# A change to a kernel

A Trainium2 kernel in raw Bass. Each change is traced through the code before it is run; then its result is given, and at the end why.

## The inputs

From the reference program:

~~~python
D_MODEL = 1024
BATCH = 1
SEQ = 2048
DEPTH = 1
RET_HEADS = 4
RET_DK = 128
RET_DV = 128
RET_WIDTH = RET_HEADS * RET_DV
RET_CHUNK = 128
ATT_HEADS = 8
ATT_KV_HEADS = 2
ATT_HEAD_DIM = 64
ATT_WIDTH = ATT_HEADS * ATT_HEAD_DIM
ATT_KV_WIDTH = ATT_KV_HEADS * ATT_HEAD_DIM
WINDOW = 128
ATT_BLOCK = 128
D_MIX = RET_WIDTH + ATT_WIDTH
SPLIT_SIZES = (RET_HEADS * RET_DK, RET_HEADS * RET_DK, RET_WIDTH, RET_WIDTH,
               ATT_WIDTH, ATT_KV_WIDTH, ATT_KV_WIDTH, ATT_WIDTH)
IN_COLS = sum(SPLIT_SIZES)
EPS = 1e-6
NEG_BIG = -1e30
kernel_name = "hymba_retention_swa_sink_sandwich"
_drawn_inputs = setup_inputs
def setup_inputs(seed: int = 0) -> dict:
    key = jax.random.key(seed)
    ks = jax.random.split(key, 7)
    x = jax.random.normal(ks[0], (BATCH, SEQ, D_MODEL), jnp.float32)
    g_pre = 1.0 + 0.02 * jax.random.normal(ks[1], (D_MODEL,), jnp.float32)
    w_in = jax.random.normal(ks[2], (D_MODEL, IN_COLS), jnp.float32) * D_MODEL ** -0.5
    sinks = 0.5 * jax.random.normal(ks[3], (ATT_HEADS,), jnp.float32)
    w_out = jax.random.normal(ks[4], (D_MIX, D_MODEL), jnp.float32) * D_MIX ** -0.5
    g_post = 1.0 + 0.02 * jax.random.normal(ks[5], (D_MODEL,), jnp.float32)
    return {"x": x, "g_pre": g_pre, "w_in": w_in, "sinks": sinks,
            "w_out": w_out, "g_post": g_post}
def setup_inputs(seed=0):
    import zlib
    import numpy as np
    out = dict(_drawn_inputs(seed))
    spreads = {}
    factors = {'sinks': 3.831, 'g_post': 3.816}
    for name, (base, spread) in spreads.items():
        noise = np.random.default_rng([zlib.crc32(name.encode()), seed]).standard_normal(out[name].shape)
        drawn = base * np.exp(spread * noise) if base else spread * noise
        out[name] = __import__('jax').numpy.asarray(drawn.astype(out[name].dtype))
    for name, factor in factors.items():
        out[name] = (out[name] * factor).astype(out[name].dtype)
    return out
~~~

## The kernel

This version passes the check below. Parts that the changes do not touch are left out, as marked.

~~~python
from contextlib import ExitStack
import concourse.bass as bass
from concourse import mybir
F32 = mybir.dt.float32
F32R = mybir.dt.float32r
ALU = mybir.AluOpType
ACT = mybir.ActivationFunctionType
P = 128
SEQ = 2048
DM = 1024
KT = DM // P
SEC = 512
HALF = 1024
HEADS = 4
CHUNKS = HALF // P
PER_SEC = SEC // P
TILES = SEQ // P
EPS = 1e-6
NEG = -1e30
KEYS = 2 * P
COL = {"rq": 0, "rk": 512, "rv": 1024, "rg": 1536, "aq": 2048, "ak": 2560, "av": 2688, "ag": 2816}
A_UNITS = [("aq", 0), ("rg", 0), ("ag", 0), ("aq", 1), ("rg", 1), ("ag", 1)]
B_UNITS = [("rk", 0), ("rv", 0), ("rq", 0), ("rk", 1), ("rv", 1), ("rq", 1)]
K_UNITS = [("ak", 0), ("av", 0), ("ak", 1), ("av", 1)]
GROUPS = {"A": ["aq", "rg", "ag"], "B": ["rk", "rv", "rq"], "K": ["ak", "av"]}
HALF_GROUPS = 3 + 2 + 6 * HEADS - 3
# ... lines 27 to 35 stand in the diff
    eng.wait_ge(sem, count)
class Phase:
    def __init__(self, kind, t, j):
        self.kind, self.t, self.j = kind, t, j
        self.p = 4 * t + j
        self.groups = GROUPS[kind]
        self.n = len(self.groups)
        first = isinstance(j, int) and j == 0 and kind == "B"
        base = {"A": 5, "B": 0 if first else 2, "K": 3}[kind] + HALF_GROUPS * t
        steps = 0 if kind == "K" or first else j
# ... lines 46 to 51 left out
def nth(p, sec):
    return 2 * p + sec + 1
def hybrid_layer(nc, x, g_pre, w_in, sinks, w_out, g_post, consts, mix, out):
    ctx = ExitStack()
    with ctx:
        def sb(name, shape, dt=F32):
            return ctx.enter_context(nc.sbuf_tensor(name, shape, dt))
        def sem(name):
            return ctx.enter_context(nc.semaphore(name))
        cst = sb("cst", [P, C_ALL])
        ident = sb("ident", [P, P])
# ... lines 63 to 69 left out
        rv_t = sb("rv_t", [P, HALF])
        rq_t = sb("rq_t", [P, HALF])
        aq_s = sb("aq_s", [P, 2, HALF], F32R)
        gate = {"rg": sb("rgate", [P, HALF]), "ag": sb("agate", [P, HALF])}
        k_nat, v_nat, p_ret = [gain[:, 2 * P * i:2 * P * (i + 1)].rearrange("p (a n) -> p a n", a=2)
                               for i in range(3)]
        state = gain[:, 6 * P:7 * P]
        state_all = sb("state_all", [P, HEADS, P])
        o_ret = sb("o_ret", [P, CHUNKS, P])
        ak_s = sb("ak_s", [P, 2, (CHUNKS + 1) * P], F32R)
# ... lines 80 to 88 stand in the diff
        sink = sb("sink", [P, 2])
        bn = sb("bn", [P, CHUNKS, 6])
        mv = sb("mv", [P, CHUNKS, 2])
        zvar = sb("zvar", [P, CHUNKS])
        rvar = sb("rvar", [P, CHUNKS])
        rscale = sb("rscale", [P, CHUNKS])
# ... lines 95 to 102 stand in the diff
        credit = sb("credit", [P, 4])
        ticket = sb("ticket", [P, 1])
        proj = [ctx.enter_context(nc.psum_tensor(f"proj{i}", [P, SEC], F32)) for i in range(2)]
        ps_a, ps_b, ps_c, ps_d, ps_e, ps_f = [
            ctx.enter_context(nc.psum_tensor(f"ps_{i}", [P, SEC], F32)) for i in "abcdef"]
        const_in = sem("const_in")
        gain_in = sem("gain_in")
        ident_made = sem("ident_made")
        halves_made = sem("halves_made")
        x_in = [sem(f"x_in{i}") for i in range(4)]
# ... lines 113 to 118 left out
        x_lo = sem("x_lo")
# ... lines 120 to 127 left out
        tanh_done = {k: sem(f"tanh_{k}") for k in ("rg", "ag")}
        gated = {k: sem(f"gated_{k}") for k in ("rg", "ag")}
# ... lines 130 to 145 left out
        rvar_ready = sem("rvar_ready")
        scale_ready = sem("scale_ready")
        o_normed = sem("o_normed")
        ret_turned = sem("ret_turned")
        combined = {k: sem(f"combined_{k}") for k in ("rg", "ag")}
        stored = {k: [sem(f"stored_{k}{i}") for i in range(2)] for k in ("rg", "ag")}
        att_consts = sem("att_consts")
        bias_made = sem("bias_made")
        att_scored = sem("att_scored")
        att_biased = sem("att_biased")
# ... lines 156 to 166 stand in the diff
        res_in = [sem(f"res_in{i}") for i in range(4)]
        out_done = sem("out_done")
        out_squared = sem("out_squared")
        out_copied = sem("out_copied")
        out_ms = sem("out_ms")
        out_var = sem("out_var")
        out_rs = sem("out_rs")
        out_added = sem("out_added")
        out_stored = [sem(f"out_stored{i}") for i in range(2)]
        w_in_v = w_in.rearrange("(k p) c -> p k c", p=P)
# ... lines 177 to 182 stand in the diff
        mix_raw = [rk_t[:, :], rv_t[:, :]]
        out_sb = [rq_t[:, :], o_flat]
        x_junk = o_flat
        out_junk = state_all[:, :, :].rearrange("p h d -> p (h d)")
        def as_group(tile):
            return tile.rearrange("p (k n) -> p k n", n=P)
        first_raw = [wraw[:, :, :], as_group(gate["rg"][:, :]), as_group(gate["ag"][:, :])]
        head_rows = [slice(0, 64), slice(64, P)]
        def mix_split(i, part):
            return big[:, 2, part, :, P * (i % 4):P * (i % 4) + P]
# ... lines 193 to 199 left out
        def x_banks(i):
            return (ps_c, ps_d) if i < 12 and i % 2 == 0 else (ps_e, ps_f)
        out_units = [(0, 0), (1, 0), (0, 1), (1, 1)] + [(i, c) for i in range(2, TILES) for c in range(2)]
# ... lines 203 to 207 left out
        def _(sp):
            def load_w(ph, g):
# ... lines 210 to 215 left out
                if kind in ("aq", "ag"):
# ... lines 217 to 228 left out
            def store(kind, t, j, sec):
                sp.wait_ge(combined[kind], nth(4 * t + j, sec))
                tile = PER_SEC * (2 * t + sec)
                dst = mix[tile:tile + PER_SEC, :, bass.ds(n_tok[kind] + j, 1), :]
# ... lines 233 to 255 left out
            sp.dma_start(cst[:, :], consts).then_inc(const_in, 16)
# ... lines 257 to 260 left out
            for t in range(2):
# ... lines 262 to 266 left out
                if t == 1:
                    store("ag", 0, 3, 0)
                load_w(nxt, 1)
                nxt = Phase("A", t, 0)
                for g in range(3):
# ... lines 272 to 275 left out
                    if t == 1 and g == 0:
                        store("ag", 0, 3, 1)
                with sp.Fori(0, HEADS - 1) as j:
                    nxt = Phase("B", t, j + 1)
                    load_w(nxt, 0)
                    store("rg", t, j, 0)
                    load_w(nxt, 1)
                    load_w(nxt, 2)
                    store("rg", t, j, 1)
                    nxt = Phase("A", t, j + 1)
                    load_w(nxt, 0)
                    store("ag", t, j, 0)
                    load_w(nxt, 1)
                    load_w(nxt, 2)
                    store("ag", t, j, 1)
                if t == 0:
                    nxt = Phase("B", 1, 0)
                    load_w(nxt, 0)
                    store("rg", 0, 3, 0)
                    load_w(nxt, 1)
                    load_w(nxt, 2)
                    store("rg", 0, 3, 1)
# ... lines 298 to 310 left out
            def store_out(i):
                if i < TILES - 1:
# ... lines 313 to 320 left out
            sp.wait_ge(x_turned, TILES)
            for q in range(8):
                load_w_out(q)
            store("rg", 1, 3, 0)
            for sec in range(2):
                for k in ("rg", "ag"):
# ... lines 327 to 329 left out
            sp.wait_ge(ret_turned, nth(7, 1))
            sp.dma_start(gain[:, :], g_post.partition_broadcast(P)).then_inc(gain_in, 16)
            store("rg", 1, 3, 1)
# ... lines 333 to 337 left out
            for i in range(TILES):
                if i + 4 < TILES:
                    if i + 4 == TILES // 2:
                        for sec in range(2):
                            for k in ("rg", "ag"):
# ... lines 343 to 345 left out
                if i + 3 < TILES:
                    load_res(i + 3)
                if i in (1, 2):
                    store("ag", 1, 3, i - 1)
            sp.wait_ge(out_stored[0], 16 * TILES // 2)
            sp.wait_ge(out_stored[1], 16 * (TILES // 2 + 1))
        @block.gpsimd
        def _(pool):
            nc.gpsimd.memset(minus_half[:, :], -0.5).then_inc(halves_made, 1)
            nc.gpsimd.memset(ident[:, :], 0.0).then_inc(ident_made, 1)
            pool.wait_ge(ident_made, 1)
            nc.gpsimd.affine_select(out=ident[:, :], in_=ident[:, :], compare_op=ALU.not_equal, fill=1.0,
# ... lines 358 to 367 left out
            def ret_power(p, sec):
                pool.wait_ge(var_ready, nth(p, sec))
                cs = slice(PER_SEC * sec, PER_SEC * (sec + 1))
# ... lines 371 to 410 left out
            def split_w_out_low(q):
                hi, lo = w_out_parts(q)
                pool.wait_ge(w_hi, IN_GROUPS + q + 1)
                nc.gpsimd.tensor_tensor(lo, w_out_raw(q), hi, ALU.subtract).then_inc(w_ready, 1)
# ... lines 415 to 428 left out
            for i in range(TILES):
                out_power(i)
                if i + 3 < TILES:
                    split_mix_low(i + 3)
        @block.tensor
        def _(pe):
            def turn_x(i):
                pe.wait_ge(x_normed, i + 1)
                if i >= 12:
                    pe.wait_ge(x_lo, 2 * i)
                elif i >= 2:
                    pe.wait_ge(x_lo, 2 * (i - 1))
                for k in range(KT):
                    last = nc.tensor.transpose(x_banks(i)[k // 4][:, P * (k % 4):P * (k % 4) + P],
                                               xt[:, i % 4, P * k:P * (k + 1)], ident[:, :])
                last.then_inc(x_turned, 1)
            def unit_half(ph, units, s, bank_free):
# ... lines 446 to 454 left out
                bank = proj[u % 2]
                for k in range(4 * half, 4 * half + 4):
                    for wp, hp in ((0, 0), (0, 1), (1, 0)):
                        last = nc.tensor.matmul(bank[:, :], wslot[:, w, wp, k, :], big[:, h, hp, k, :],
                                                start=(k == 0 and wp + hp == 0), stop=(k == KT - 1 and wp == 1))
                if half == 1:
                    last.then_inc(unit_done, 1)
            def evacuated(kind, sec, p):
                return (gated if kind in gated else copied)[kind], nth(p, sec)
            def ret_score(p, c):
                sec, par = c // PER_SEC, slice(c * P, (c + 1) * P)
                if c % PER_SEC == 0:
                    for k in ("rk", "rv", "rq"):
                        pe.wait_ge(copied[k], nth(p, sec))
                nc.tensor.transpose(ps_a[:, 0:P], rk_t[:, par], ident[:, :])
                nc.tensor.transpose(ps_a[:, P:2 * P], rv_t[:, par], ident[:, :])
                nc.tensor.matmul(ps_b[:, 0:P], rk_t[:, par], rq_t[:, par],
                                 start=True, stop=True).then_inc(ret_scored, 1)
            def ret_sum(p, c):
                n = CHUNKS * p + c
                pe.wait_ge(kv_copied, n + 1)
                pe.wait_ge(ret_masked, n + 1)
                pe.wait_ge(state_ready, (CHUNKS + 1) * p + c + 1)
                nc.tensor.matmul(ps_c[:, P:2 * P], k_nat[:, c % 2, :], v_nat[:, c % 2, :], start=True, stop=True)
                nc.tensor.matmul(ps_c[:, 0:P], p_ret[:, c % 2, :], v_nat[:, c % 2, :], start=True, stop=False)
                nc.tensor.matmul(ps_c[:, 0:P], rq_t[:, c * P:(c + 1) * P], state[:, :],
                                 start=False, stop=True).then_inc(ret_summed, 1)
# ... lines 482 to 539 stand in the diff
                ph = Phase("A", t, j)
                for s in range(12):
                    if s == 7:
                        ret_turn(ph.p, 0)
                    if 0 <= s - 1 < CHUNKS:
                        ret_sum(ph.p, s - 1)
# ... lines 546 to 552 stand in the diff
                    u = s // 2
                    if u >= 2:
                        free = evacuated(*A_UNITS[u - 2], ph.p)
                    else:
                        free = evacuated(*B_UNITS[4 + u], ph.p)
                    unit_half(ph, A_UNITS, s, free)
            def phase_b(t, j, att_t, att_p):
                ph = Phase("B", t, j)
                for s in range(12):
                    if att_p is not None:
                        att_steps(att_p, att_t, s)
# ... lines 564 to 566 left out
                    if s in (0, 6) and isinstance(j, int) and j == 0:
                        pe.wait_ge(x_lo, 2 * PER_SEC * (2 * t + s // 6 + 1))
                    if u >= 2:
                        free = evacuated(*B_UNITS[u - 2], ph.p)
                    elif att_p is not None:
                        free = evacuated(*A_UNITS[4 + u], att_p)
# ... lines 573 to 575 left out
            def turn_v(t, sec):
                pe.wait_ge(copied["av"], nth(t, sec))
                if sec == 1:
                    pe.wait_ge(v_kept, nth(t, 0))
                for b in range(PER_SEC):
                    at = SEC * sec + P * b
                    last = nc.tensor.transpose(ps_f[:, P * b:P * (b + 1)], gate["rg"][:, at:at + P],
                                               ident[:, :])
                last.then_inc(v_turned, 1)
            def phase_k(t):
                ph = Phase("K", t, 0)
                for s in range(8):
                    if t == 0 and s < 4:
                        turn_x(8 + s)
                    if s == 5:
                        if t == 0:
                            pe.wait_ge(x_lo, 24)
# ... lines 593 to 596 left out
                pe.wait_ge(copied["ak"], nth(t, 1))
# ... lines 598 to 608 left out
            def out_half(n, half):
                i, c = out_units[n]
                bank = out_banks[n % 3]
                if half == 0:
# ... lines 613 to 616 left out
                    elif n == 2:
                        pe.wait_ge(v_kept, nth(1, 1))
# ... lines 619 to 624 left out
                for k in range(4 * half, 4 * half + 4):
                    for mp, wp in ((0, 0), (0, 1), (1, 0)):
                        last = nc.tensor.matmul(bank[:, :], mix_split(i, mp)[:, k, :],
                                                big[:, w_out_at(c), wp, k, :],
                                                start=(k == 0 and mp + wp == 0), stop=(k == KT - 1 and mp == 1))
                if half == 1:
                    last.then_inc(out_done, 1)
            for n in range(2 * TILES):
                for half in range(2):
                    if 2 * n + half < 12:
                        att_steps(7, 1, 2 * n + half)
                    out_half(n, half)
        @block.scalar
        def _(act):
            def x_square(i):
# ... lines 640 to 644 left out
                nc.scalar.activation(x_junk, xt[:, i % 4, :], ACT.Square,
                                     accum_out=xss[:, i % 2, 0:1]).then_inc(x_squared, 1)
            def x_high(i):
                b, at = (i // PER_SEC) % 3, P * (i % PER_SEC)
# ... lines 649 to 651 left out
                for h, bank in enumerate(x_banks(i)):
                    nc.scalar.copy(big[:, b, 0, 4 * h:4 * h + 4, at:at + P],
                                   bank[:, :].rearrange("p (k n) -> p k n", n=P)).then_inc(x_hi, 1)
            def first_high(g):
# ... lines 656 to 659 left out
                nc.scalar.copy(wslot[:, g, 0, :, :], first_raw[g]).then_inc(w_hi, 1)
            def split_high(ph, g, used):
                act.wait_ge(raw_in, 32 * (ph.w + g) - 32)
                act.wait_ge(unit_done, used)
                nc.scalar.copy(wslot[:, ph.slot(g), 0, :, :], wraw[:, :, :]).then_inc(w_hi, 1)
            def w_out_high(q):
# ... lines 666 to 668 left out
                nc.scalar.copy(w_out_parts(q)[0], w_out_raw(q)).then_inc(w_hi, 1)
            def mix_high(i):
# ... lines 671 to 675 left out
                nc.scalar.copy(mix_split(i, 0), mix_raw[i % 2].rearrange("p (g n) -> p g n", n=P)
# ... lines 677 to 681 left out
            def evacuate(ph, units, u):
                kind, sec = units[u]
                bank, cols = proj[u % 2], slice(SEC * sec, SEC * (sec + 1))
                act.wait_ge(unit_done, ph.u + u + 1)
                if kind in ("rg", "ag"):
                    act.wait_ge(stored[kind][sec], 16 * ph.p + 16)
                    nc.scalar.activation(gate[kind][:, cols], bank[:, :], ACT.Tanh,
                                         scale=0.5).then_inc(tanh_done[kind], 1)
                    return
                if kind == "aq":
                    for h, rows in enumerate(head_rows):
                        last = nc.scalar.activation(aq_s[rows, h, cols], bank[rows, :], ACT.Copy,
                                                    scale=0.125)
                    last.then_inc(aq_hi, 1)
                    return
                if kind == "ak":
                    cols = slice(P + SEC * sec, P + SEC * (sec + 1))
                    for h, rows in enumerate(head_rows):
                        for copy_rows in head_rows:
                            last = nc.scalar.copy(ak_s[copy_rows, h, cols], bank[rows, :])
                    last.then_inc(ak_hi, 1)
                    return
                if kind == "av":
                    act.wait_ge(stored["rg"][sec], 16 * ph.p + 16)
                dst = {"rk": rk_t, "rv": rv_t, "rq": rq_t, "av": gate["rg"]}[kind]
                nc.scalar.copy(dst[:, cols], bank[:, :]).then_inc(copied[kind], 1)
            def ret_copies(p, c):
                act.wait_ge(ret_scored, CHUNKS * p + c + 1)
# ... lines 710 to 734 stand in the diff
                for s in range(12):
                    if s >= 2 and s % 2 == 0:
                        evacuate(ph, A_UNITS, s // 2 - 1)
                    if s < CHUNKS:
                        if s == 0:
                            act.wait_ge(zeta_here, ph.p + 1)
                        ret_copies(ph.p, s)
                    if s == 0:
                        split_high(ph, 2, ph.u)
                    if s in (8, 10) and nxt is not None:
                        split_high(nxt, s // 2 - 4, ph.group_used(s // 2 - 4))
                    for step, i in extra.get(s, ()):
                        step(i)
                evacuate(ph, A_UNITS, 5)
            def phase_b(t, j, att_t, att_p):
                ph = Phase("B", t, j)
                nxt = Phase("K", t, 0) if isinstance(j, int) and j == 0 else Phase("A", t, j)
                for s in range(12):
# ... lines 753 to 759 stand in the diff
                            x_square(7)
                        if s == 1:
                            first_high(2)
                    if att_p is None and 3 <= s < 7:
                        x_square(5 + s)
                    if s == 0 and att_p is not None:
                        split_high(ph, 2, ph.u)
                    if s in (8, 10):
                        split_high(nxt, s // 2 - 4, ph.group_used(s // 2 - 4))
                evacuate(ph, B_UNITS, 5)
            def keep_v(t, sec):
                act.wait_ge(v_turned, nth(t, sec))
                nc.scalar.copy(av_n[:, 1 + PER_SEC * sec:1 + PER_SEC * (sec + 1), :],
                               ps_f[:, :].rearrange("p (b n) -> p b n", n=P)).then_inc(v_kept, 1)
            def phase_k(t):
                ph, nxt = Phase("K", t, 0), Phase("A", t, 0)
                if t == 1:
                    act.wait_ge(att_summed, 4 * CHUNKS)
                    nc.scalar.copy(ak_s[:, :, 0:P], ak_s[:, :, CHUNKS * P:(CHUNKS + 1) * P])
                    nc.scalar.copy(ak_lo[:, 0:P], ak_lo[:, CHUNKS * P:(CHUNKS + 1) * P])
                    nc.scalar.copy(av_n[:, 0, :], av_n[:, CHUNKS, :])
# ... lines 781 to 796 left out
                if t == 0:
                    act.wait_ge(x_normed, TILES)
# ... lines 799 to 817 left out
            def out_square(n):
                i, c = out_units[n]
                act.wait_ge(out_done, n + 1)
                if i >= 2 and c == 0:
                    act.wait_ge(out_ms, i - 1)
                if n >= 1:
                    act.wait_ge(out_squared, n)
                nc.scalar.activation(out_junk, out_banks[n % 3][:, :], ACT.Square,
                                     accum_out=xss[:, i % 2, c:c + 1]).then_inc(out_squared, 1)
            w_out_high(4)
            w_out_high(5)
            for n in range(2 * TILES):
# ... lines 830 to 836 stand in the diff
                        w_out_high(5 + s)
                    if s in (3, 7):
                        mix_high(2 + s // 7)
                    if half == 1 and n >= 4 and n % 2 == 0 and n // 2 + 2 < TILES:
                        mix_high(n // 2 + 2)
            out_square(2 * TILES - 1)
        @block.vector
        def _(dve):
            for i, (k, sec) in enumerate((k, sec) for k in ("rg", "ag") for sec in range(2)):
                nc.vector.memset(credit[:, i:i + 1], 0.0).then_inc(stored[k][sec], 16)
            def x_norm(i):
# ... lines 848 to 851 left out
                nc.vector.tensor_scalar(xz[:, b:b + 1], xss[:, b, 0:1], 1.0 / DM, EPS, ALU.mult,
                                        ALU.add).then_inc(x_var, 1)
                dve.wait_ge(x_rs, i + 1)
                nc.vector.scalar_tensor_tensor(out=xt[:, i % 4, :], in0=xt[:, i % 4, :],
                                               scalar=xr[:, b:b + 1], in1=gain[:, :], op0=ALU.mult,
                                               op1=ALU.mult).then_inc(x_normed, 1)
            def x_low(i):
                b, at = (i // PER_SEC) % 3, P * (i % PER_SEC)
                for h, bank in enumerate(x_banks(i)):
                    ks = slice(4 * h, 4 * h + 4)
                    dve.wait_ge(x_hi, 2 * i + h + 1)
                    nc.vector.tensor_tensor(big[:, b, 1, ks, at:at + P],
                                            bank[:, :].rearrange("p (k n) -> p k n", n=P),
                                            big[:, b, 0, ks, at:at + P], ALU.subtract).then_inc(x_lo, 1)
            def query_low(p, sec):
                cols = slice(SEC * sec, SEC * (sec + 1))
                bank = proj[A_UNITS.index(("aq", sec)) % 2]
                dve.wait_ge(aq_hi, nth(p, sec))
                for h, rows in enumerate(head_rows):
                    last = nc.vector.scalar_tensor_tensor(out=aq_s[head_rows[1 - h], h, cols], in0=bank[rows, :],
                                                          scalar=0.125, in1=aq_s[rows, h, cols],
                                                          op0=ALU.mult, op1=ALU.subtract)
                last.then_inc(copied["aq"], 1)
            def key_low(t, sec):
                cols = slice(P + SEC * sec, P + SEC * (sec + 1))
                bank = proj[K_UNITS.index(("ak", sec)) % 2]
                dve.wait_ge(ak_hi, nth(t, sec))
                for h, rows in enumerate(head_rows):
                    last = nc.vector.tensor_tensor(ak_lo[rows, cols], bank[rows, :], ak_s[rows, h, cols],
                                                   ALU.subtract)
                last.then_inc(copied["ak"], 1)
            def make_gate(kind, p, sec):
                g = gate[kind][:, SEC * sec:SEC * (sec + 1)]
                bank = proj[A_UNITS.index((kind, sec)) % 2]
                dve.wait_ge(tanh_done[kind], nth(p, sec))
                nc.vector.scalar_tensor_tensor(out=g, in0=g, scalar=1.0, in1=bank[:, :], op0=ALU.add,
                                               op1=ALU.mult).then_inc(gated[kind], 1)
            def combine(kind, p, sec):
                g = gate[kind][:, SEC * sec:SEC * (sec + 1)]
# ... lines 891 to 899 stand in the diff
                else:
                    dve.wait_ge(state_saved, HEADS)
                    nc.vector.tensor_copy(state[:, :], state_all[:, bass.ds(j, 1), :]).then_inc(state_ready, 1)
# ... lines 903 to 909 stand in the diff
                nc.vector.tensor_copy(o_ret[:, c, :], ps_c[:, 0:P]).then_inc(o_copied, 1)
                dve.wait_ge(state_ready, (CHUNKS + 1) * p + c + 1)
                nc.vector.scalar_tensor_tensor(out=state[:, :], in0=state[:, :], scalar=ca[:, H_GC:H_GC + 1],
                                               in1=ps_c[:, P:2 * P], op0=ALU.mult,
                                               op1=ALU.add).then_inc(state_ready, 1)
            def ret_stats(p, c):
                dve.wait_ge(o_copied, CHUNKS * p + c + 1)
                nc.vector.bn_stats(bn[:, c, :], o_ret[:, c, :]).then_inc(bn_done, 1)
                wait_apart(dve, bn_done, CHUNKS * p + c + 1)
                nc.vector.bn_aggr(mv[:, c, :], bn[:, c, :]).then_inc(aggr_done, 1)
            def ret_var(p, sec):
                cs = slice(PER_SEC * sec, PER_SEC * (sec + 1))
                dve.wait_ge(aggr_done, CHUNKS * p + PER_SEC * (sec + 1))
                nc.vector.tensor_scalar(zvar[:, cs], mv[:, cs, 1], ca[:, H_XI2:H_XI2 + 1], EPS, ALU.mult,
                                        ALU.add).then_inc(var_ready, 1)
            def ret_norm(p, sec):
                cs = slice(PER_SEC * sec, PER_SEC * (sec + 1))
                dve.wait_ge(rvar_ready, nth(p, sec))
                nc.vector.tensor_scalar(rscale[:, cs], rvar[:, cs], ca[:, H_XIH:H_XIH + 1], None,
                                        ALU.mult).then_inc(scale_ready, 1)
                dve.wait_ge(scale_ready, nth(p, sec))
                for c in range(PER_SEC * sec, PER_SEC * (sec + 1)):
                    last = nc.vector.tensor_scalar(o_ret[:, c, :], o_ret[:, c, :], mv[:, c, 0:1],
                                                   rscale[:, c:c + 1], ALU.subtract, ALU.mult)
# ... lines 934 to 961 stand in the diff
                dve.wait_ge(att_consts, 2 * p + 2)
                for h in range(2):
                    nc.vector.tensor_scalar(bias[:, h, :], cst[:, C_DIST:C_DIST + KEYS],
                                            cb[:, H_SLOPE + h:H_SLOPE + h + 1], None,
# ... lines 966 to 977 stand in the diff
                nc.vector.tensor_copy(ca[:, :], cst[:, bass.ds(C_HEAD + N_HEAD * j, N_HEAD)]).then_inc(ret_consts, 1)
                load_state(t, j, p)
                dve.wait_ge(ret_consts, p + 1)
                for s in range(12):
                    if s in (2, 8):
                        query_low(p, s // 8)
                    if s == 4:
                        make_gate("rg", p, 0)
                    if s == 6:
                        make_gate("ag", p, 0)
                    if s == 10:
                        make_gate("rg", p, 1)
# ... lines 990 to 999 left out
                    if s == 8:
                        ret_var(p, 1)
                        dve.wait_ge(state_ready, (CHUNKS + 1) * (p + 1))
                        combine("rg", p, 0)
# ... lines 1004 to 1007 left out
                    if s in x_tiles:
                        x_low(x_tiles[s])
                make_gate("ag", p, 1)
                combine("rg", p, 1)
            def phase_b(att_t, att_p):
                if att_p is None:
                    for i in range(4, 8):
                        x_low(i)
                        if i + 2 < 8:
                            x_norm(i + 2)
                    for i in range(8, 12):
                        x_norm(i)
# ... lines 1020 to 1026 stand in the diff
            for i in range(4):
                x_low(i)
                x_norm(i + 2)
            dve.wait_ge(const_in, 32)
            for t in range(2):
                phase_b(0, None if t == 0 else 3)
                if t == 0:
                    for i in range(8, 12):
                        if i == 11:
                            key_low(0, 0)
# ... lines 1037 to 1039 left out
                    dve.wait_ge(x_normed, TILES)
# ... lines 1041 to 1047 left out
            def w_out_low(q):
                w = IN_GROUPS + q
                hi, lo = w_out_parts(q)
                dve.wait_ge(w_hi, w + 1)
                nc.vector.tensor_tensor(lo, w_out_raw(q), hi, ALU.subtract).then_inc(w_out_ready, 1)
            def out_gain(n):
# ... lines 1054 to 1058 left out
                nc.vector.tensor_tensor(out_sb[i % 2][:, cols], out_banks[n % 3][:, :], gain[:, cols],
                                        ALU.mult).then_inc(out_copied, 1)
            def out_finish(i):
# ... lines 1062 to 1064 left out
                nc.vector.tensor_tensor(xss[:, b, 0:1], xss[:, b, 0:1], xss[:, b, 1:2],
                                        ALU.add).then_inc(out_ms, 1)
                dve.wait_ge(out_ms, i + 1)
                nc.vector.tensor_scalar(xz[:, b:b + 1], xss[:, b, 0:1], 1.0 / DM, EPS, ALU.mult,
                                        ALU.add).then_inc(out_var, 1)
# ... lines 1070 to 1073 left out
                parts = [slice(0, DM)] if i < TILES - 1 else [slice(0, SEC), slice(SEC, DM)]
                for cols in parts:
                    nc.vector.scalar_tensor_tensor(out=o[:, cols], in0=o[:, cols], scalar=xr[:, b:b + 1],
                                                   in1=xt[:, i % 4, cols], op0=ALU.mult,
                                                   op1=ALU.add).then_inc(out_added, 1)
# ... lines 1079 to 1081 left out
                else:
                    out_gain(n)
            for s in range(12):
                if s == 2:
                    dve.wait_ge(gain_in, 32)
                att_steps(7, 1, s)
                if s == 0:
                    w_out_low(4)
                    w_out_low(5)
                if s >= 2 and s % 2 == 0:
# ... lines 1092 to 1105 stand in the diff
        h = c[:, C_HEAD + N_HEAD * j:C_HEAD + N_HEAD * (j + 1)]
# ... lines 1107 to 1113 stand in the diff
        h[:, H_ZETA] = decay ** (P - 1.0 - i) * P ** -0.5
    return c.astype(np.float32)
def kernel(x, g_pre, w_in, sinks, w_out, g_post):
    import numpy as np
    import concourse.bacc as bacc
    from concourse.bass_utils import run_bass_kernel_spmd
    nc = bacc.Bacc("TRN2", target_bir_lowering=False, num_devices=1)
    arrays = {"x": np.ascontiguousarray(x).reshape(SEQ, DM), "g_pre": np.ascontiguousarray(g_pre),
              "w_in": np.ascontiguousarray(w_in), "sinks": np.ascontiguousarray(sinks),
              "w_out": np.ascontiguousarray(w_out), "g_post": np.ascontiguousarray(g_post),
              "consts": shape_constants()}
    args = [nc.dram_tensor(n, a.shape, F32, kind="ExternalInput").ap() for n, a in arrays.items()]
    mix = nc.dram_tensor("mix", (TILES, P, 2 * HEADS, P), F32, kind="Internal").ap()
# ... lines 1127 to 1130 left out
~~~

## The check

Each version is built for the chip and then run in the instruction-level simulator with its race detector on. The run must end, and the outputs must be finite and agree with the reference within bounds. A version can fail by a data race, a semaphore race, a deadlock, NaN or inf, wrong values, a read of memory that it has not written, or a refusal by the build. The simulator fills memory that was never written with NaN and refuses most reads of bytes that still belong to an earlier tile.

## Change 1, to the kernel above

~~~diff
--- before.py
+++ after.py
@@ -27,9 +27,9 @@
 HALF_UNITS = 2 * HALF_GROUPS
 IN_GROUPS = 2 * HALF_GROUPS
 OUT_CHUNKS = DM // P
-C_MASK, C_DIST, C_HEAD, N_HEAD = 0, P, P + KEYS, 8
+C_MASK, C_DIST, C_HEAD, N_HEAD = 0, 2 * P, 2 * P + KEYS, 8
 C_ALL = C_HEAD + HEADS * N_HEAD
-H_SLOPE, H_GCINV, H_GC, H_XI2, H_XIH, H_ZETA = 0, 2, 3, 4, 5, 6
+H_SLOPE, H_GCINV2, H_GC, H_XI2, H_XIH, H_ZETA = 0, 2, 3, 4, 5, 6
 def wait_apart(eng, sem, count):
     if not isinstance(count, int):
         eng.wait_ge(sem, 1)
@@ -80,9 +80,9 @@
         ak_lo = sb("ak_lo", [P, (CHUNKS + 1) * P], F32R)
         av_n = sb("av_n", [P, CHUNKS + 1, P])
         bias = sb("bias", [P, 2, KEYS])
-        score = sb("score", [P, 2, 2, KEYS + 1])
+        biased = sb("biased", [P, 2, KEYS])
+        score = sb("score", [P, 2, 2, P + 1])
         p_t = sb("p_t", [P, 2, 2, P])
-        o_att = sb("o_att", [P, P])
         ca = sb("ca", [P, N_HEAD])
         cb = sb("cb", [P, N_HEAD])
         cz = sb("cz", [P, 1])
@@ -95,8 +95,8 @@
         minus_half = sb("minus_half", [P, PER_SEC])
         top = sb("top", [P, 2, 2])
         ntop = sb("ntop", [P, 2, 2])
-        esum = sb("esum", [P, 4, 2])
-        rsum = sb("rsum", [P, 4, 2])
+        esum = sb("esum", [P, 2, 2])
+        rsum = sb("rsum", [P, 2, 2])
         xss = sb("xss", [P, 2, 2])
         xz = sb("xz", [P, 2])
         xr = sb("xr", [P, 2])
@@ -156,11 +156,10 @@
         max_ready = sem("max_ready")
         exp_done = sem("exp_done")
         p_turned = sem("p_turned")
-        p_copied = sem("p_copied")
+        p_masked = sem("p_masked")
+        p_scaled = sem("p_scaled")
         rsum_ready = sem("rsum_ready")
         att_summed = sem("att_summed")
-        oatt_scaled = sem("oatt_scaled")
-        att_turned = sem("att_turned")
         mix_in = [sem(f"mix_in{i}") for i in range(2)]
         mix_hi = sem("mix_hi")
         mix_ready = sem("mix_ready")
@@ -177,6 +176,8 @@
         w_out_v = w_out.rearrange("(k p) c -> p k c", p=P)
         w_out_pair = w_out[4 * P:, :].rearrange("(h k q) c -> h q k c", h=2, k=HEADS)
         n_tok = {"rg": 0, "ag": HEADS}
+        masks = cst[:, C_MASK:C_MASK + 2 * P].rearrange("p (e n) -> p e n", e=2)
+        turned = [ps_d, ps_e]
         def hbuf(t, sec):
             return (2 * t + sec) % 3
         o_flat = o_ret[:, :, :].rearrange("p c d -> p (c d)")
@@ -482,58 +483,44 @@
             def ret_turn(p, sec):
                 pe.wait_ge(o_normed, nth(p, sec))
                 for c in range(PER_SEC):
-                    last = nc.tensor.transpose(ps_d[:, c * P:(c + 1) * P], o_ret[:, PER_SEC * sec + c, :],
+                    last = nc.tensor.transpose(turned[sec][:, c * P:(c + 1) * P], o_ret[:, PER_SEC * sec + c, :],
                                                ident[:, :])
                 last.then_inc(ret_turned, 1)
             def att_score(p, t, b):
                 if b % PER_SEC == 0:
                     pe.wait_ge(copied["aq"], nth(p, b // PER_SEC))
                     pe.wait_ge(copied["ak"], nth(t, 1))
-                if b >= 1:
-                    pe.wait_ge(att_biased, CHUNKS * p + b)
+                if b >= 2:
+                    pe.wait_ge(att_biased, CHUNKS * p + b - 1)
                 lo = P if t == 0 and b == 0 else 0
-                for h, bank in ((0, ps_a), (1, ps_b)):
-                    rows = head_rows[h]
-                    nc.tensor.matmul(bank[:, lo:KEYS], aq_s[:, h, b * P:(b + 1) * P],
+                for h, rows in enumerate(head_rows):
+                    out = (ps_a, ps_b)[b % 2][:, KEYS * h + lo:KEYS * (h + 1)]
+                    nc.tensor.matmul(out, aq_s[:, h, b * P:(b + 1) * P],
                                      ak_s[:, h, b * P + lo:b * P + KEYS], start=True, stop=False)
-                    last = nc.tensor.matmul(bank[:, lo:KEYS], aq_s[rows, h, b * P:(b + 1) * P],
+                    last = nc.tensor.matmul(out, aq_s[rows, h, b * P:(b + 1) * P],
                                             ak_lo[rows, b * P + lo:b * P + KEYS], start=False, stop=True)
                 last.then_inc(att_scored, 1)
-            def att_turn_p(p, t, b):
-                pe.wait_ge(exp_done, CHUNKS * p + b + 1)
+            def att_turn_p(p, b):
+                pe.wait_ge(p_scaled, CHUNKS * p + b + 1)
                 for h in range(2):
-                    for e in range(1 if t == 0 and b == 0 else 0, 2):
-                        at = P * (2 * h + e)
-                        last = nc.tensor.transpose(ps_c[:, at:at + P], score[:, b % 2, h, P * e:P * (e + 1)],
-                                                   ident[:, :])
+                    last = nc.tensor.transpose(ps_c[:, P * h:P * (h + 1)], score[:, b % 2, h, 0:P], ident[:, :])
                 last.then_inc(p_turned, 1)
             def att_sum(p, t, b):
-                pe.wait_ge(p_copied, CHUNKS * p + b + 1)
+                pe.wait_ge(p_masked, CHUNKS * p + b + 1)
                 if b == 0:
                     pe.wait_ge(v_kept, nth(t, 1))
                 es = (1,) if t == 0 and b == 0 else (0, 1)
-                for h in range(2):
+                for h, rows in enumerate(head_rows):
                     for e in es:
-                        last = nc.tensor.matmul(ps_e[:, 64 * h:64 * h + 64], p_t[:, h, e, :],
-                                                av_n[:, b + e, 64 * h:64 * h + 64],
+                        last = nc.tensor.matmul(turned[b // PER_SEC][rows, P * (b % PER_SEC):P * (b % PER_SEC + 1)],
+                                                av_n[:, b + e, rows], p_t[:, h, e, :],
                                                 start=(e == es[0]), stop=(e == 1))
                 last.then_inc(att_summed, 1)
-            def att_turn_o(p, b):
-                pe.wait_ge(oatt_scaled, CHUNKS * p + b + 1)
-                if b % PER_SEC == 0:
-                    if b == 0:
-                        pe.wait_ge(combined["rg"], nth(p, 1))
-                    else:
-                        pe.wait_ge(combined["ag"], nth(p, 0))
-                nc.tensor.transpose(ps_d[:, P * (b % PER_SEC):P * (b % PER_SEC) + P], o_att[:, :],
-                                    ident[:, :]).then_inc(att_turned, 1)
             def att_steps(p, t, s):
-                if 0 <= s - 4 < CHUNKS:
-                    att_turn_o(p, s - 4)
                 if 0 <= s - 3 < CHUNKS:
                     att_sum(p, t, s - 3)
                 if 0 <= s - 2 < CHUNKS:
-                    att_turn_p(p, t, s - 2)
+                    att_turn_p(p, s - 2)
                 if s < CHUNKS:
                     att_score(p, t, s)
             def phase_a(t, j, x_tiles):
@@ -546,7 +533,8 @@
                     if s < CHUNKS:
                         ret_score(ph.p, s)
                     if s == 11:
-                        pe.wait_ge(combined["rg"], nth(ph.p, 0))
+                        if x_tiles:
+                            pe.wait_ge(x_lo, 2 * TILES)
                         ret_turn(ph.p, 1)
                     if s in x_tiles:
                         turn_x(x_tiles[s])
@@ -710,25 +698,25 @@
                 nc.scalar.copy(k_nat[:, c % 2, :], ps_a[:, 0:P])
                 nc.scalar.activation(v_nat[:, c % 2, :], ps_a[:, P:2 * P], ACT.Copy,
                                      scale=cz[:, 0:1]).then_inc(kv_copied, 1)
-            def att_exp(p, t, b):
+            def att_exp(p, b):
                 act.wait_ge(max_ready, CHUNKS * p + b + 1)
-                lo = P if t == 0 and b == 0 else 0
                 for h in range(2):
-                    s = score[:, b % 2, h, lo:KEYS + 1]
-                    last = nc.scalar.activation(s, s, ACT.Exp, bias=ntop[:, b % 2, h:h + 1],
-                                                accum_out=esum[:, b % 4, h:h + 1])
+                    c = score[:, b % 2, h, :]
+                    last = nc.scalar.activation(c, c, ACT.Exp, bias=ntop[:, b % 2, h:h + 1],
+                                                accum_out=esum[:, b % 2, h:h + 1])
                 last.then_inc(exp_done, 1)
-            def att_copy_p(p, t, b):
-                act.wait_ge(p_turned, CHUNKS * p + b + 1)
-                lo = 1 if t == 0 and b == 0 else 0
-                nc.scalar.copy(p_t[:, :, lo:2, :],
-                               ps_c[:, :].rearrange("p (h e n) -> p h e n", h=2, e=2)[:, :, lo:2, :]
-                               ).then_inc(p_copied, 1)
-            def att_steps(p, t, s):
-                if 0 <= s - 2 < CHUNKS:
-                    att_copy_p(p, t, s - 2)
+            def att_scale(p, b):
+                act.wait_ge(exp_done, CHUNKS * p + b + 1)
+                act.wait_ge(rsum_ready, CHUNKS * p + b + 1)
+                for h in range(2):
+                    c = score[:, b % 2, h, 0:P]
+                    last = nc.scalar.activation(c, c, ACT.Copy, scale=rsum[:, b % 2, h:h + 1])
+                last.then_inc(p_scaled, 1)
+            def att_steps(p, s):
+                if 0 <= s - 1 < CHUNKS:
+                    att_scale(p, s - 1)
                 if s < CHUNKS:
-                    att_exp(p, t, s)
+                    att_exp(p, s)
             def phase_a(t, j, extra):
                 ph, nxt = Phase("A", t, j), None if t == 1 and isinstance(j, int) else after_a(t, j)
                 nc.scalar.copy(cz[:, 0:1], cst[:, bass.ds(C_HEAD + H_ZETA + N_HEAD * j, 1)]).then_inc(zeta_here, 1)
@@ -753,7 +741,7 @@
                     if s >= 2 and s % 2 == 0:
                         evacuate(ph, B_UNITS, s // 2 - 1)
                     if att_p is not None:
-                        att_steps(att_p, att_t, s)
+                        att_steps(att_p, s)
                     elif s < 4:
                         x_high(4 + s)
                         if s == 0:
@@ -830,7 +818,7 @@
                 for half in range(2):
                     s = 2 * n + half
                     if s < 12:
-                        att_steps(7, 1, s)
+                        att_steps(7, s)
                     if half == 0 and n >= 1:
                         out_square(n - 1)
                     if s in (1, 2):
@@ -891,9 +879,9 @@
                 if kind == "rg":
                     dve.wait_ge(ret_turned, nth(p, sec))
                 else:
-                    dve.wait_ge(att_turned, CHUNKS * p + PER_SEC * (sec + 1))
+                    dve.wait_ge(att_summed, CHUNKS * p + PER_SEC * (sec + 1))
                 dve.wait_ge(gated[kind], nth(p, sec))
-                nc.vector.tensor_tensor(g, ps_d[:, :], g, ALU.mult).then_inc(combined[kind], 1)
+                nc.vector.tensor_tensor(g, turned[sec][:, :], g, ALU.mult).then_inc(combined[kind], 1)
             def load_state(t, j, p):
                 if t == 0:
                     nc.vector.memset(state[:, :], 0.0).then_inc(state_ready, 1)
@@ -903,7 +891,7 @@
             def ret_mask(p, c):
                 dve.wait_ge(ret_scored, CHUNKS * p + c + 1)
                 nc.vector.scalar_tensor_tensor(out=p_ret[:, c % 2, :], in0=ps_b[:, 0:P],
-                                               scalar=ca[:, H_GCINV:H_GCINV + 1], in1=cst[:, C_MASK:C_MASK + P],
+                                               scalar=ca[:, H_GCINV2:H_GCINV2 + 1], in1=masks[:, 1, :],
                                                op0=ALU.mult, op1=ALU.mult).then_inc(ret_masked, 1)
             def ret_state(p, c):
                 dve.wait_ge(ret_summed, CHUNKS * p + c + 1)
@@ -934,28 +922,30 @@
                 last.then_inc(o_normed, 1)
             def att_bias(p, t, b):
                 dve.wait_ge(att_scored, CHUNKS * p + b + 1)
-                lo = P if t == 0 and b == 0 else 0
-                par = b % 2
-                nc.vector.tensor_copy(score[:, par, :, KEYS], sink[:, :])
-                for h, bank in ((0, ps_a), (1, ps_b)):
-                    last = nc.vector.tensor_tensor_reduce(score[:, par, h, lo:KEYS], bank[:, lo:KEYS],
-                                                          bias[:, h, lo:KEYS], 1.0, sink[:, h:h + 1], ALU.add,
-                                                          ALU.max, top[:, par, h:h + 1])
+                bank = (ps_a, ps_b)[b % 2][:, :].rearrange("p (h k) -> p h k", h=2)
+                par, alone = b % 2, t == 0 and b == 0
+                lo = P if alone else 0
+                nc.vector.tensor_copy(score[:, par, :, P], sink[:, :])
+                for h in range(2):
+                    last = nc.vector.tensor_tensor_reduce(
+                        score[:, par, h, 0:P] if alone else biased[:, h, :], bank[:, h, lo:KEYS],
+                        bias[:, h, lo:KEYS], 1.0, sink[:, h:h + 1], ALU.add, ALU.max, top[:, par, h:h + 1])
                 last.then_inc(att_biased, 1)
                 dve.wait_ge(att_biased, CHUNKS * p + b + 1)
+                if not alone:
+                    nc.vector.tensor_tensor(score[:, par, :, 0:P], biased[:, :, 0:P], biased[:, :, P:KEYS],
+                                            ALU.max)
                 nc.vector.tensor_scalar(ntop[:, par, :], top[:, par, :], -1.0, None,
                                         ALU.mult).then_inc(max_ready, 1)
-            def att_scale(p, b):
-                par = b % 4
+            def att_inverse(p, b):
                 dve.wait_ge(exp_done, CHUNKS * p + b + 1)
-                nc.vector.reciprocal(rsum[:, par, :], esum[:, par, :]).then_inc(rsum_ready, 1)
-                dve.wait_ge(att_summed, CHUNKS * p + b + 1)
-                dve.wait_ge(rsum_ready, CHUNKS * p + b + 1)
-                nc.vector.scalar_tensor_tensor(
-                    out=o_att[:, :].rearrange("p (h d) -> p h d", h=2),
-                    in0=ps_e[:, 0:P].rearrange("p (h d) -> p h d", h=2), scalar=0.5,
-                    in1=rsum[:, par, :].unsqueeze(2).to_broadcast([P, 2, 64]),
-                    op0=ALU.mult, op1=ALU.mult).then_inc(oatt_scaled, 1)
+                nc.vector.reciprocal(rsum[:, b % 2, :], esum[:, b % 2, :]).then_inc(rsum_ready, 1)
+            def att_mask(p, b):
+                dve.wait_ge(p_turned, CHUNKS * p + b + 1)
+                nc.vector.tensor_tensor(
+                    p_t[:, :, :, :],
+                    ps_c[:, 0:2 * P].rearrange("p (h n) -> p h n", h=2).unsqueeze(2).to_broadcast([P, 2, 2, P]),
+                    masks.unsqueeze(1).to_broadcast([P, 2, 2, P]), ALU.mult).then_inc(p_masked, 1)
             def att_start(p, j):
                 nc.vector.tensor_copy(cb[:, :], cst[:, bass.ds(C_HEAD + N_HEAD * j, N_HEAD)]).then_inc(att_consts, 1)
                 nc.vector.tensor_copy(sink[:, :], sink_all[:, :, bass.ds(j, 1)]).then_inc(att_consts, 1)
@@ -966,12 +956,16 @@
                                             ALU.mult).then_inc(bias_made, 1)
                 dve.wait_ge(bias_made, 2 * p + 2)
             def att_steps(p, t, s):
-                if s == 8:
-                    combine("ag", p, 0)
-                if 0 <= s - 3 < CHUNKS:
-                    att_scale(p, s - 3)
+                if 0 <= s - 1 < CHUNKS:
+                    att_inverse(p, s - 1)
+                if 0 <= s - 2 < CHUNKS:
+                    att_mask(p, s - 2)
                 if s < CHUNKS:
                     att_bias(p, t, s)
+                if s == 7:
+                    combine("ag", p, 0)
+                if s == 11:
+                    combine("ag", p, 1)
             def phase_a(t, j, x_tiles):
                 ph = Phase("A", t, j)
                 p = ph.p
@@ -1020,7 +1014,6 @@
                     return
                 for s in range(12):
                     att_steps(att_p, att_t, s)
-                combine("ag", att_p, 1)
             dve.wait_ge(gain_in, 16)
             x_norm(0)
             x_norm(1)
@@ -1092,14 +1085,14 @@
                     out_unit(s // 2 - 1)
                 if s in (2, 3):
                     w_out_low(4 + s)
-            combine("ag", 7, 1)
             for n in range(5, 2 * TILES):
                 out_unit(n)
 def shape_constants():
     import numpy as np
     c = np.zeros((P, C_ALL), np.float64)
     i = np.arange(P)
-    c[:, C_MASK:C_MASK + P] = i[:, None] <= i[None, :]
+    c[:, C_MASK:C_MASK + P] = 0.5 * (i[:, None] > i[None, :])
+    c[:, C_MASK + P:C_MASK + 2 * P] = 0.5 * (i[:, None] <= i[None, :])
     dist = i[:, None] + P - np.arange(KEYS)[None, :]
     c[:, C_DIST:C_DIST + KEYS] = np.where((dist >= 0) & (dist < P), -dist, -1e33)
     for j in range(HEADS):
@@ -1107,7 +1100,7 @@
         decay = 1.0 - 2.0 ** (-5.0 - j)
         h[:, H_SLOPE] = 2.0 ** -(j + 1.0)
         h[:, H_SLOPE + 1] = 2.0 ** -(j + 5.0)
-        h[:, H_GCINV] = decay ** -float(P)
+        h[:, H_GCINV2] = 2.0 * decay ** -float(P)
         h[:, H_GC] = decay ** float(P)
         h[:, H_XI2] = decay ** (2.0 * (i + 1))
         h[:, H_XIH] = 0.5 * decay ** (i + 1.0)
~~~

### Trace

1. Hunks in order.
- Constants: mask area grows to 2P columns; `C_DIST` 256, `C_HEAD` 512, `C_ALL` 544; `H_GCINV2`.
- SBUF: new `biased` [P,2,256]; `score` shrinks to [P,2,2,129]; `o_att` removed; `esum`/`rsum` get 2 slots.
- Semaphores: `p_masked`, `p_scaled` added; `p_copied`, `oatt_scaled`, `att_turned` removed.
- New names `masks`, `turned = [ps_d, ps_e]`.
- TensorE: `ret_turn` writes `turned[sec]`; `att_score` puts both heads in `(ps_a, ps_b)[b % 2]`; `att_turn_p` does 2 transposes into `ps_c[:, 0:256]`; `att_sum` writes `turned[b // 4][rows, ...]`; `att_turn_o` removed with its two `combined` waits.
- TensorE `phase_a` s=11: `combined["rg"]` wait replaced by `x_lo >= 32`.
- ScalarE: `att_exp` on 129 columns, new `att_scale`, `att_copy_p` removed.
- VectorE: `combine` reads `turned[sec]`, waits `att_summed`; `ret_mask` uses `masks[:, 1, :]`; `att_bias` folds through `biased`; `att_inverse`, `att_mask` new; combines at s=7, 11.
- Host constants: two half-valued masks.

2. Do the values survive the fold? Query i sees old key k when k>i and new key k when k≤i, so exactly one half is live per column and `max` selects it. After the transpose, row is key and column is query: `masks[0]` (row>col) selects the old block, `masks[1]` the new one. Both carry the 0.5 that `att_scale` used to apply. For the `alone` block `es = (1,)` uses only `masks[1]`. In retention, 2.0·decay^-P × 0.5 equals the old factor. The arithmetic holds.

3. Does `start=True` for h=1 spoil h=0 in the shared score bank? The Trainium skill, "PSUM — Partial Sum Buffer", states that the first-matmul flag clears bits, not data, over the bank. The h=0 pair has finished accumulating before h=1 starts, so nothing is overwritten. In `att_sum` the outputs sit at partitions 0–63 and 64–127 with M=64, fp32 operands, and each group closes before the next opens. Legal and exact.

4. Can the waits cycle? TensorE step s: `att_sum(s-3)` needs `p_masked`, from VectorE step s-1; `att_turn_p(s-2)` needs `p_scaled`, from ScalarE step s-1; `att_score(s)`. ScalarE step s: `att_scale(s-1)` needs `rsum_ready`, which VectorE issues first in step s after `exp_done` from ScalarE step s-1; `att_exp(s)` needs `att_bias(s)`, which needs TensorE step s. Each wait points to an earlier step or earlier position. `combine("ag", p, 0)` at s=7 needs `att_summed` 8p+4, reached at TensorE s=6; s=11 needs 8p+8, reached at s=10. No cycle.

5. Score banks. For b≥2, `att_biased >= 8p+b-1` means block b-2 (same bank) has been read; b=7 waits 8p+6, block 5. For b=0, 1 the previous readers are ScalarE `ret_copies` on `ps_a` and `ret_mask` on `ps_b`; TensorE waited `kv_copied` and `ret_masked` for c=7 in `ret_sum`. Going back to phase A, `ret_score(p, 0)` follows `att_turn_p(7)`, whose `p_scaled` chain passes through `max_ready` of blocks 6 and 7. Closed both ways.

6. `ps_c` and `p_t`. `att_turn_p(b)` overwrites what `att_mask(b-1)` read; `att_sum(b-1)` comes just before in the same step and waits `p_masked >= 8p+b`. `att_mask(b)` overwrites `p_t` read by `att_sum(b-1)`; it waits `p_turned`, posted by a transpose after those matmuls, and the Trainium skill, "TensorE: Matmul & The Clock Gate", gives matmuls in-order completion. For b=0, `ps_c` was last read by `ret_state(7)`, which VectorE follows with `dve.wait_ge(state_ready, ...)` before `att_bias(0)`. These pairs are ordered.

7. The removed `combined` waits: who guards `turned`? `att_sum(p, 0)` at s=3 overwrites `ps_d` read by `combine("rg", p, 0)`; VectorE issues that combine before `att_mask(0)`, whose `p_masked` TensorE waits for. The same route covers `ps_e` at b=4 against `combine("rg", p, 1)`. `ret_turn(p, 0)` at s=7 waits `o_normed`, and `ret_sum` waits `ret_masked`, both posted by VectorE instructions after the previous `combine("ag", ·, 0/1)`. These rest on later instructions of the same in-order VectorE queue, with intervening semaphored work. `ps_e` also holds x tiles ≥12: `x_lo >= 32` protects `ret_turn(·,1)`, and `turn_x` waits `x_lo >= 2i`. `out_banks` is defined in lines left out, so its overlap with `ps_d`/`ps_e` is not judged.

8. `score` slot reuse. `att_bias(b)` writes slot b%2 while `att_turn_p(b-2)` read it. It waits `att_scored >= 8p+b+1`, and `att_score(b)` follows `att_turn_p(b-2)` in the same TensorE step. The sink column was read by `att_exp(b-2)`; `att_inverse(b-1)` waited `exp_done` beyond it. Guarded.

9. `esum`/`rsum` with 2 slots. `att_exp(b)` writes `esum[b%2]`, read by `att_inverse(b-2)`; ScalarE has waited `rsum_ready >= 8p+b` in `att_scale(b-1)`. `att_inverse(b)` writes `rsum[b%2]`, read by `att_scale(b-2)`; `exp_done(b)` comes from a later ScalarE instruction, and `att_mask(b-2)` had already waited `p_turned`, itself behind `p_scaled(b-2)`: `att_mask(b-2)` runs at step b, `att_inverse(b)` at step b+1. Two slots suffice.

10. Same-engine neighbours. The Trainium skill, "VectorE: DVE Perf Modes", warns that a read-after-write between consecutive VectorE instructions needs a semaphore. The fold `max` reads `biased` after `dve.wait_ge(att_biased, ...)`, which is attached to the h=1 reduce. ScalarE `att_scale` waits `exp_done` before reading `c`. The fold's output and the sink copy carry no increment of their own; `max_ready` on the following `ntop` instruction covers them by queue order. The next block's write of `biased` follows the fold's read, with `att_inverse`, `att_mask` and the sink copy between. Is that write-after-read ordered? For b=1: `att_inverse(0)` waits `exp_done` 8p+1, which waited `max_ready` 8p+1, issued after the fold. Every later block has the same chain; across heads, `p_turned` of block 7 supplies it.

11. Operands and first reads. `att_mask` has one PSUM input and 4-dimensional patterns with broadcast steps; both SBUF inputs of the fold start at partition 0. `biased` is written in full before each fold; the `alone` block skips it. `att_mask` reads `ps_c[:, 0:256]`, both halves just written. `combine("ag")` reads a bank fully written by four blocks × two heads. Masked `alone` entries near -1e33·slope give exp 0, finite. SBUF: +2048 `biased`, +512 `cst`, −2048 `score`, −512 `o_att`, −32: slightly smaller.

12. Weighing. No fault appeared in the printed lines: values, counts and bank reuse close. The riskiest new access is the TensorE overwrite of `ps_d`/`ps_e` after the `combined` waits were dropped, closed by `pe.wait_ge(p_masked, ...)` in `att_sum`, `pe.wait_ge(o_normed, ...)` in `ret_turn` and `pe.wait_ge(x_lo, 2 * TILES)`. The remaining possible fault is a PSUM race in the final output loop, whose bank lines are left out. The version is expected to pass.

Verdict before the run: it passes the check (chance of passing: 66 in 100).

### Result

The version failed with a data race.

~~~text
PsumBankConflict: PSUM bank conflict (core 0): PE WRITE(ps_a) and the earlier PE WRITE(ps_a) both use PSUM bank 2, partitions 0-31, and nothing orders them: the earlier instruction is PE instruction #546 and engine PE is only synchronized with PE instructions through #492. PSUM collision: two Tensor Engine matmuls from different row tiles (stationary operands at SBUF partitions 0 and 64, tiling mode 64x128) write the same PSUM bank quadrant (partitions 0-127 and 0-127) without ordering. The PE array runs different row tiles of one tiling mode concurrently; on trn2 this is NRT error 1004 (PSUM_COLLISION) at 4 or more fp32 columns per matmul and silently wrong sums at 1-2 columns.
Prior Instruction I-1466 :  PE Matmult out=[dt.float32@ps_a_set+128:[[512, 128], [1, 128]]] in=[dt.float32r@ak_lo_set+128:[[1152, 64], [1, 128]], dt.float32r@aq_s_set:[[2048, 64], [1, 128]]] start_tensor_calc=False stop_tensor_calc=True tile_size=(64, 128) tile_position=(0, 0) 
Current Instruction I-1468 :  PE Matmult out=[dt.float32@ps_a_set+384:[[512, 128], [1, 128]]] in=[dt.float32r@ak_lo_set+73856:[[1152, 64], [1, 128]], dt.float32r@aq_s_set+132096:[[2048, 64], [1, 128]]] start_tensor_calc=False stop_tensor_calc=True tile_size=(64, 128) tile_position=(64, 0)  update:S[att_scored]++1
~~~

## Trying a fix

The message names two TensorE matmuls into `ps_a`: I-1466 writes from column 128, I-1468 from column 384. Both take 64 contraction rows of `ak_lo`, at tile positions (0, 0) and (64, 0). They are the `ak_lo[rows, ...]` matmuls of heads 0 and 1 in `att_score` for the `alone` block, where `lo` is 128: 256·0+128 and 256·1+128. The line `out = (ps_a, ps_b)[b % 2][:, KEYS * h + lo:KEYS * (h + 1)]` put both heads in one bank; before, each had its own. Queue order does not separate row tiles, and disjoint columns do not help. Step 3 weighed only the accumulation bits. A repair must make head 1's matmul wait for head 0's completion. Per-head banks would need the old wait on block b-1, losing the alternation. `att_sum` contracts all 128 rows, so it lacks this slip.

~~~diff
--- before.py
+++ after.py
@@ -157,4 +157,5 @@
         exp_done = sem("exp_done")
         p_turned = sem("p_turned")
+        head_scored = sem("head_scored")
         p_masked = sem("p_masked")
         p_scaled = sem("p_scaled")
@@ -498,6 +499,10 @@
                     nc.tensor.matmul(out, aq_s[:, h, b * P:(b + 1) * P],
                                      ak_s[:, h, b * P + lo:b * P + KEYS], start=True, stop=False)
+                    if h == 1:
+                        pe.wait_ge(head_scored, CHUNKS * p + b + 1)
                     last = nc.tensor.matmul(out, aq_s[rows, h, b * P:(b + 1) * P],
                                             ak_lo[rows, b * P + lo:b * P + KEYS], start=False, stop=True)
+                    if h == 0:
+                        last.then_inc(head_scored, 1)
                 last.then_inc(att_scored, 1)
             def att_turn_p(p, b):
~~~

Head 0's low matmul posts `head_scored` on completion, and head 1's waits for it, so the two row tiles cannot overlap. Each block posts once, eight per head pair, so `CHUNKS * p + b + 1` is the right count; the producer precedes the wait in the queue, so no deadlock. The semaphore total stays within what the change freed: three removed, three added. Reuse two blocks later is ordered by `att_biased`. A hidden fault in unprinted output-bank lines remains the main risk. Chance of passing: 82 in 100.

The patched version passed the check.

The pass confirms that a completion wait between the two heads' `ak_lo` matmuls cures the fault, though the patched version was not run on a chip. Both heads still share a bank and `(ps_a, ps_b)[b % 2]` still alternates. "A repair must make head 1's matmul wait" is too strong: a bank per head also separates them, at the price that the try names. No other printed place needs mending.

## Why change 1 failed

The rule comes from the message and from the Trainium skill, "PSUM — Partial Sum Buffer": TensorE writes from different row tiles of one tiling mode must not reach one bank × quadrant unsynchronised. A chip is exposed if the two overlap; whether the full-row matmul between them keeps them apart was not run. Before the change, `for h, bank in ((0, ps_a), (1, ps_b))` gave each row tile its own bank.

The trace in hindsight. Step 3 visited the place and asked only about accumulation bits: "The h=0 pair has finished accumulating before h=1 starts, so nothing is overwritten." It took issue order as completion before the next start, and never looked at the partition range of the operands in `att_score`. The printed `rows` start at 0 and 64 there, and the diff replaced a bank chosen by `h` with one chosen by `b % 2`. The PSUM page cited in that same step warns about different row tiles in one bank.

Step 3 was right about `att_sum`: its outputs at partitions 0 and 64 are column tiles on different quadrants, and they stand unchanged in the patched version. Step 12's "No fault appeared in the printed lines" was false, since the two colliding writes are printed, and its "bank reuse close" left out the two heads of one block. It also named the overwrite of `ps_d`/`ps_e` as the riskiest access and the final output loop as the remaining possible fault; the fault lay in neither. Step 5, on reuse of the score banks between blocks, is not what the message reports, and the patched version leaves those waits as they were. The step 11 sum holds: 2048 + 512 − 2048 − 512 − 32 = −32 bytes.

To carry over. When a change moves matmul outputs into a shared PSUM bank, check the start partition and height of each matmul's operands: matmuls with fewer than 128 rows starting at different partitions are different row tiles. Where two of them in one tiling mode would write the same bank × quadrant, give them separate banks or make the later one wait for the earlier one's completion, even when their columns are disjoint.
